# A change to a kernel

A Trainium2 kernel in Tile. Each change is traced through the code before it is run; then its result is given, and at the end why.

## The inputs

From the reference program:

~~~python
D_MODEL = 1024
BATCH = 1
SEQ = 512
DEPTH = 2
CHUNK = 64
N_A_LAYERS = DEPTH // 2
N_B_LAYERS = DEPTH - N_A_LAYERS
GMLP_BLOCK = 128
GMLP_WIDTH = D_MODEL
GMLP_GROUPS = 8
GMLP_GROUP_DIM = GMLP_WIDTH // GMLP_GROUPS
N_HEADS = 16
HEAD_DIM = D_MODEL // N_HEADS
LEFT_CHUNKS = 8
BAND = (LEFT_CHUNKS + 1) * CHUNK
PAD = LEFT_CHUNKS * CHUNK
REL_CLIP = 128
REL_SIZE = 2 * REL_CLIP + 1
D_FF = ((8 * D_MODEL // 3 + 127) // 128) * 128
CONV_WIDTH = 3
EPS = 1e-6
NEG_INF = -1e30
DEPTH_2 = 1
HEAD_DIM_2 = 64
FOX_HEADS = D_MODEL // 2 // HEAD_DIM_2
RWKV_HEADS = D_MODEL // 2 // HEAD_DIM_2
FOX_WIDTH = FOX_HEADS * HEAD_DIM_2
RWKV_WIDTH = RWKV_HEADS * HEAD_DIM_2
D_MIX = FOX_WIDTH + RWKV_WIDTH
Q_BLOCK = 128
RMS_EPS = 1e-6
LNX_EPS = 64e-5
DECAY_LORA = max(32, int(round(1.8 * D_MODEL ** 0.5 / 32)) * 32)
ICLR_LORA = max(32, int(round(1.8 * D_MODEL ** 0.5 / 32)) * 32)
GATE_LORA = max(32, int(round(0.6 * D_MODEL ** 0.8 / 32)) * 32)
FOX_COLS = sum(FOX_SPLITS)
def setup_inputs(seed=0):
    out = dict(first_inputs(seed))
    for name, value in second_inputs(seed + 1).items():
        if name != "x":
            out[name + "_2"] = value
    return out
def setup_inputs(seed=0):
    import zlib
    import numpy as np
    out = dict(_drawn_inputs(seed))
    spreads = {}
    factors = {'kv_norm_g': 3.061,
     'b_norm_g': 5.455,
     'norm1_g_2': 3.347,
     'fox_qn_g_2': 7.299,
     'fox_kn_g_2': 8.0,
     'fox_on_g_2': 18.885,
     'rw_decay_up_2': 8.0,
     'rw_a0_2': 3.077,
     'rw_iclr_up_2': 3.083,
     'rw_lnx_g_2': 21.804,
     'rw_lnx_b_2': 24.329,
     'final_g_2': 7.917,
     'norm2_g_2': 3.243}
    for name, (base, spread) in spreads.items():
        noise = np.random.default_rng([zlib.crc32(name.encode()), seed]).standard_normal(out[name].shape)
        drawn = base * np.exp(spread * noise) if base else spread * noise
        out[name] = __import__('jax').numpy.asarray(drawn.astype(out[name].dtype))
    for name, factor in factors.items():
        out[name] = (out[name] * factor).astype(out[name].dtype)
    return out
~~~

## The kernel

This version passes the check below. Parts that the changes do not touch are left out, as marked.

~~~python
# ... lines 1 to 4 stand in the diff
F32 = mybir.dt.float32
F32R = mybir.dt.float32r
BF16 = mybir.dt.bfloat16
I32 = mybir.dt.int32
AF = mybir.ActivationFunctionType
ALU = mybir.AluOpType
AX = mybir.AxisListType
PSUM = bass.MemoryType.PSUM
DRAM = bass.MemoryType.DRAM
S = 512
D = 1024
KD = D // 128
NT = S // 128
DFF = 2816
NEG = -1e30
class Builder:
    def __init__(self, tc, a, out):
        self.tc, self.nc, self.a, self.out = tc, tc.nc, a, out
        self.dbg = {}
        self.wsz = 2048
        self.rawb = 2
    def mark(self, name):
        pass
    def pool(self, **kw):
        if kw.get("space") is not DRAM:
            kw["reuse_waits"] = "tile"
        return self.tc.tile_pool(**kw)
    def t(self, name="t"):
        return self.tmp.tile([128, S], F32, name=name, tag="t")
    def op(self, dt=F32R, name="op"):
        return self.ops.tile([128, S], dt, name=name, tag="op")
    def split(self, src, name="sp", pool=None):
        nc = self.nc
        pool = pool or self.ops
        hi, lo = (pool.tile([128, S], F32R, name=name + x, tag="op") for x in "hl")
        nc.scalar.copy(hi, src)
        nc.vector.tensor_sub(lo, src, hi)
        return hi, lo
    def split_scaled(self, src, col, name="sg"):
        nc = self.nc
        hi, lo = self.op(name=name + "h"), self.op(name=name + "l")
        nc.scalar.activation(hi, src, AF.Copy, scale=col)
        nc.vector.scalar_tensor_tensor(lo, src, col, hi, op0=ALU.mult, op1=ALU.subtract)
        return hi, lo
    def weights(self, w, k0, nk, c0, cn, gain=None):
        nc = self.nc
        raw = self.wp.tile([128, self.wsz], F32, name="wraw", tag="wraw", bufs=self.rawb)
        hi = self.wp.tile([128, self.wsz], F32R, name="whi", tag="whi")
        lo = self.wp.tile([128, self.wsz], F32R, name="wlo", tag="wlo")
        n = nk * cn
        r3, h3, l3 = (x[:, :n].rearrange("p (k n) -> p k n", k=nk) for x in (raw, hi, lo))
        nc.sync.dma_start(r3, w[k0 * 128:(k0 + nk) * 128, c0:c0 + cn].rearrange("(k p) n -> p k n", p=128))
        if gain is None:
            nc.scalar.copy(hi[:, :n], raw[:, :n])
            nc.vector.tensor_sub(lo[:, :n], raw[:, :n], hi[:, :n])
        else:
            for k in range(nk):
                g = self.col(gain, k0 + k)
                nc.scalar.activation(h3[:, k], r3[:, k], AF.Copy, scale=g)
                nc.vector.scalar_tensor_tensor(l3[:, k], r3[:, k], g, h3[:, k], op0=ALU.mult, op1=ALU.subtract)
        return [(h3[:, k], l3[:, k]) for k in range(nk)]
    def ksplit(self, n, cn):
        out, k = [], 0
        while k < n:
            c = min(self.wsz // cn, n - k)
            out.append((k, c))
            k += c
        return out
    def dense(self, w, krow0, xs, c0, cn, evac, gw=512, gain=None):
        nc = self.nc
        nk = len(xs)
        g0 = 0
        while g0 < cn:
            gn = min(gw, cn - g0)
            nm = -(-gn // 128)
            ps = [self.ps.tile([128, S], F32, name="mm", tag="mm") for _ in range(nm)]
            for (k0, kn) in self.ksplit(nk, gn):
                wt = self.weights(w, krow0 + k0, kn, c0 + g0, gn, gain)
                for m in range(nm):
                    mc = min(128, gn - m * 128)
                    for k in range(kn):
                        wh, wl = wt[k]
                        xh, xl = xs[k0 + k]
                        cols = slice(m * 128, m * 128 + mc)
                        first, last = (k0 + k == 0), (k0 + k == nk - 1)
# ... lines 90 to 92 left out
                    if k0 + kn == nk:
                        evac(g0 // 128 + m, ps[m])
            g0 += gn
    def dense_tok(self, w, xs, c0, evac, gain=None):
        nc = self.nc
        nk = len(xs)
        ps = [self.ps.tile([128, 512], F32, name="mm", tag="mm") for _ in range(NT)]
        for (k0, kn) in self.ksplit(nk, 512):
            wt = self.weights(w, k0, kn, c0, 512, gain)
            for t in range(NT):
                tt = slice(t * 128, t * 128 + 128)
                for k in range(kn):
                    wh, wl = wt[k]
                    xh, xl = xs[k0 + k]
                    first, last = (k0 + k == 0), (k0 + k == nk - 1)
# ... lines 108 to 110 left out
                if k0 + kn == nk:
                    evac(t, ps[t])
# ... lines 113 to 128 left out
        ps = self.ps.tile([128, S], F32, name="rs", tag="rs", bufs=1)
        nc.tensor.matmul(ps, self.ones, acc, start=True, stop=True)
# ... lines 131 to 142 left out
    def residual(self, m, ps):
        nc = self.nc
        nc.vector.tensor_add(self.hT[m], ps, self.hT[m])
        self.sumsq(self.hT[m], self.acc, m == 0)
    def residual2(self, m, ps):
        self.residual(m, ps)
        self.sumsq2(m)
    def sumsq2(self, m):
# ... lines 151 to 154 left out
        nc.scalar.activation(sq, self.hT[m], AF.Square, scale=self.col("final_norm_g", m))
# ... lines 156 to 162 left out
    def setup(self, keep):
# ... lines 164 to 168 left out
        nc.gpsimd.affine_select(ident, ident, pattern=[[1, 128]], base=0, channel_multiplier=-1,
                                compare_op=ALU.is_equal, fill=0.0)
# ... lines 171 to 175 left out
        ps = self.ps.tile([128, S], F32, name="rp", tag="mm")
# ... lines 177 to 179 left out
    def params(self):
# ... lines 181 to 185 left out
        for n in ("a_norm_g", "a_v_norm_g", "kv_norm_g", "b_norm_g", "f_norm_g", "final_norm_g",
# ... lines 187 to 193 left out
        ps = self.ps.tile([128, S], F32, name="rp", tag="mm")
# ... lines 195 to 212 left out
        ps = self.ps.tile([128, S], F32, name="rp", tag="mm")
# ... lines 214 to 233 left out
    def col(self, n, k):
        r, _ = self.cols[n]
        return self.colt[:, r + k:r + k + 1]
    def x_dma(self, h):
        x = self.a["x"].rearrange("b s d -> (b s) d")
        v = [self.op(F32, "xin") for _ in range(NT)]
# ... lines 240 to 242 left out
    def load_x(self):
# ... lines 244 to 247 left out
        for m in range(KD):
# ... lines 249 to 253 left out
            self.xs0.append(self.split_scaled(ps, self.gain0[:, m:m + 1]))
            nc.scalar.copy(self.hT[m], ps)
    def gmlp(self):
# ... lines 257 to 264 left out
        v = [[None, None] for _ in range(NT)]
        vss = self.keep_rstd.tile([128, 2 * NT], F32, name="vss", tag="vss")
        for h in range(2):
            def ev(t, ps, h=h):
                v[t][h] = self.op(F32, "v")
                nc.scalar.activation(v[t][h], ps, AF.Gelu_apprx_tanh, scale=rcol[:, t:t + 1])
                j = self.t("jk")
                nc.vector.scalar_tensor_tensor(j, v[t][h], 1.0, v[t][h], op0=ALU.mult, op1=ALU.mult,
                                               accum_out=vss[:, 2 * t + h:2 * t + h + 1])
            self.dense_tok(w_in, xs, 1024 + 512 * h, ev)
# ... lines 275 to 295 left out
        def ev_u(m, ps):
# ... lines 297 to 305 left out
            nc.vector.scalar_tensor_tensor(s.rearrange("p (n i) -> p n i", n=NT),
                                           p2.rearrange("p (n i) -> p n i", n=NT), self.col("a_v_norm_g", m),
# ... lines 308 to 310 left out
            ys[m] = self.split(s, "y")
        self.dense(w_in, 0, xs, 0, 1024, ev_u)
        self.new_acc()
        self.dense(w_out, 0, ys, 0, 1024, self.residual)
# ... lines 315 to 325 left out
    def ffn(self, l):
# ... lines 327 to 332 left out
        def conv(r, ps):
# ... lines 334 to 337 left out
            nc.scalar.activation(y, y0, AF.Identity, scale=c(2), bias=c(3))
# ... lines 339 to 341 left out
        for h in range(2):
            acts = [None] * 11
            for m0, mn in ((0, 4), (4, 4), (8, 3)):
# ... lines 345 to 347 left out
                def ev_gate(m, ps):
# ... lines 349 to 351 left out
                    acts[m0 + m] = self.split(g, "ac")
                c0 = (h * 11 + m0) * 128
                self.dense(w_in, 0, xs, c0, mn * 128, ev_up)
                self.dense(w_in, 0, xs, DFF + c0, mn * 128, ev_gate)
# ... lines 356 to 359 left out
            else:
                self.new_acc()
                ev_dn = self.residual2 if l else self.residual
            self.dense(w_dn, h * 11, acts, 0, 1024, ev_dn)
    def rel_bias(self):
# ... lines 365 to 367 left out
        rev = self.t("rev")[:16, :384]
        nc.vector.memset(rev, 0.0)
        nc.vector.tensor_scalar(rev[:, 128:383], rb[:, 1:256][:, ::-1], rb[:, 256:257], None, op0=ALU.subtract)
        scr = self.dram.tile([16, 384], F32, name="relscr")
        nc.scalar.dma_start(scr, rev)
        sk = self.relsk = self.dram.tile([16, 128 * 512 + 512], F32, name="relsk")
        pitch = 128 * 512 + 512
        for m in range(8):
            nc.scalar.dma_start(
                bass.AP(tensor=sk.tensor, offset=sk.offset + 2 * m * pitch, ap=[[513, 128], [pitch, 2], [1, 383]]),
                bass.AP(tensor=scr.tensor, offset=scr.offset + 2 * m * 384, ap=[[0, 128], [384, 2], [1, 383]]))
    def rel_tile(self, m):
        nc, sk = self.nc, self.relsk
        pitch = 128 * 512 + 512
        T = self.misc.tile([128, 2, 256], F32, name="relT", tag="relT", bufs=2)
        nc.sync.dma_start(T, bass.AP(tensor=sk.tensor, offset=sk.offset + 2 * m * pitch + 127,
                                     ap=[[512, 128], [pitch, 2], [1, 256]]))
        nc.gpsimd.memset(T[0:64, :, 192:256], NEG)
        return T
    def attn_v(self):
        self.mark("attn_v")
        nc = self.nc
        self.xa = [self.split(self.hT[k]) for k in range(KD)]
        rstd = self.arstd = self.rstd_from(self.acc)
        rcol = self.rstd_cols(rstd)
        v = self.v = [[None, None] for _ in range(NT)]
        for h in range(2):
            def ev_v(t, ps, h=h):
                v[t][h] = self.op(F32, "v")
                nc.scalar.activation(v[t][h], ps, AF.Copy, scale=rcol[:, t:t + 1])
            self.dense_tok(self.a["w_kv"], self.xa, 1024 + 512 * h, ev_v, gain="kv_norm_g")
    def attn_qko(self):
        self.mark("attn_qk")
        tc, nc, a = self.tc, self.nc, self.a
# ... lines 402 to 426 stand in the diff
            if i == 0:
                T[m] = self.rel_tile(m)
            pS = self.ps2.tile([128, S], F32, name="pS", tag="pS")[:, :n * W].rearrange("p (j w) -> p j w", j=n)
            for x, j in enumerate(js):
                for y in range(2):
                    nc.tensor.matmul(pS[:, x], Q[m][j][y][:, i * 128:(i + 1) * 128], K[m][j][:, :W], start=y == 0, stop=y == 1)
            nc.vector.tensor_add(pS[:, :, W - b:], pS[:, :, W - b:], T[m][:, js[0]:js[0] + n, 256 - b:])
            st = self.misc.tile([128, 3, 2], F32, name="st", tag="st", bufs=8)
            nc.vector.tensor_reduce(st[:, 0, :n], pS, axis=AX.X, op=ALU.max, negate=True)
# ... lines 436 to 446 stand in the diff
                for k in range(i + 1):
                    c = slice(x * W + k * 128, x * W + k * 128 + 128)
                    nc.tensor.transpose(pT[:, c], P[:, x, k * 128:(k + 1) * 128], self.ident)
            t = self.t("PT")
            nc.scalar.copy(t[:, :len(js) * W], pT[:, :len(js) * W])
            for x, j in enumerate(js):
                PT[m, i, j] = t[:, x * W:x * W + W]
        def values(m, i):
            if i == 0:
                pO[m] = self.ps2.tile([128, S], F32, name="pO", tag="pO", bufs=1)
            for k in range(i + 1):
                for j in range(2):
                    c = (m % 4) * 128 + 64 * j
# ... lines 460 to 466 stand in the diff
            nc.tensor.matmul(ps, w[1], x[0], start=False, stop=k == KD - 1)
        def column(wt, m, evac):
            ps = self.ps.tile([128, S], F32, name="mm", tag="mm")
            c = slice(m % 2 * 128, m % 2 * 128 + 128)
# ... lines 471 to 481 stand in the diff
                    yield from column(k, m, ev_k)
                    if m % 2 and g < 3:
                        nk = wk(g + 1)
                    yield from column(q, m, ev_q)
                if g < 3:
                    nq = wq(g + 1)
# ... lines 488 to 527 stand in the diff
        self.sc = self.keep.tile([128, KD], F32, name="silc")
        r, k = self.cols["c_2"]
        nc.scalar.activation(self.sc, self.colt[:, r:r + k], AF.Silu)
    def ada_part(self, i):
        nc = self.nc
        w = self.a["ada_w_2"][0]
        acc = self.ada.tile([128, 512], F32, name="adaacc", tag="acc", bufs=1)
        for k in range(KD):
            t = self.ada.tile([128, 512], F32, name="adaw", tag="w", bufs=3)
            nc.sync.dma_start(t, w[k * 128:(k + 1) * 128, i * 512:(i + 1) * 512])
            if k == 0:
                nc.scalar.activation(acc, t, AF.Copy, scale=self.sc[:, 0:1])
            else:
                nc.scalar.activation(t, t, AF.Copy, scale=self.sc[:, k:k + 1])
                nc.gpsimd.tensor_add(acc, acc, t)
        ps = self.ps.tile([128, S], F32, name="adaT", tag="mm")
        for j in range(4):
            nc.tensor.transpose(ps[:, j * 128:(j + 1) * 128], acc[:, j * 128:(j + 1) * 128], self.ident)
        nc.vector.reduce_sum(self.mod[:, 4 * i:4 * i + 4], ps.rearrange("p (j k) -> p j k", j=4), axis=AX.X)
        r, _ = self.cols["ada_b_2"]
        nc.vector.tensor_add(self.mod[:, 4 * i:4 * i + 4], self.mod[:, 4 * i:4 * i + 4],
                             self.colt[:, r + 4 * i:r + 4 * i + 4])
    def gains(self, n, j):
        g = self.keep.tile([128, KD], F32, name=f"gain{j}")
        r, k = self.cols[n]
        self.nc.vector.scalar_tensor_tensor(g, self.mod[:, 8 * j:8 * j + 8], 1.0, self.colt[:, r:r + k],
                                            op0=ALU.add, op1=ALU.mult)
        return g
    RW0 = 2072
    E05 = 0.6065306597126334
    def final_norm1(self):
        self.mark("final_norm1")
        nc = self.nc
        e = 1e-6
        y, s1, n1, n2, r, s2, n3, n4 = (self.t(n) for n in ("rr", "s1", "n1", "n2", "r", "s2", "n3", "n4"))
# ... lines 563 to 569 left out
        f, _ = self.cols["final_norm_g"]
# ... lines 571 to 573 left out
        for k in range(KD):
            t = self.t("nm")
            nc.vector.scalar_tensor_tensor(t, self.hT[k], G[:, k:k + 1], y, op0=ALU.mult, op1=ALU.mult)
            hi, lo = self.op(name="nmh"), self.op(name="nml")
            nc.scalar.activation(hi, t, AF.Identity, bias=sh[:, k:k + 1])
            nc.vector.scalar_tensor_tensor(lo, t, sh[:, k:k + 1], hi, op0=ALU.add, op1=ALU.subtract)
            out.append((hi, lo))
        nc.vector.tensor_scalar(s2, p1, 1.0 / D, e, op0=ALU.mult, op1=ALU.add)
        self.newton_rsqrt(s2, r, n3, n4)
        for k in range(KD):
            nc.vector.scalar_tensor_tensor(self.hT[k], self.hT[k], self.col("final_norm_g", k), r,
                                           op0=ALU.mult, op1=ALU.mult)
        return out
    def consts2(self, pool):
# ... lines 588 to 597 left out
        nc.gpsimd.affine_select(self.mS, self.mS, pattern=[[1, 128]], base=0, channel_multiplier=-1,
                                compare_op=ALU.is_gt, fill=0.0)
        self.mSI = pool.tile([128, 3, 128], F32, name="mSI")
        nc.gpsimd.memset(self.mSI, 1.0)
        for i in range(2):
            nc.gpsimd.affine_select(self.mSI[:, i], self.mSI[:, i], pattern=[[1, 128]], base=0, channel_multiplier=-1,
                                    compare_op=ALU.is_ge, fill=0.0)
# ... lines 605 to 607 left out
        nc.gpsimd.affine_select(self.cmask, self.cmask, pattern=[[-1, 128]], base=0, channel_multiplier=1,
                                compare_op=ALU.is_ge, fill=NEG)
# ... lines 610 to 620 left out
        ps = self.ps.tile([128, S], F32, name="hs", tag=tag, bufs=2)
        self.nc.tensor.matmul(ps, self.blk, src, start=True, stop=True)
        return ps
    def mixed(self, i, ps, dst, n=128):
        nc = self.nc
        r, _ = self.cols["rw_mu_2"]
        nc.scalar.activation(dst[:n], ps[:n], AF.Copy, scale=self.cols2[:n, i:i + 1])
        nc.vector.scalar_tensor_tensor(dst[:n, 1:], ps[:n, :S - 1], self.colt[:n, r + i:r + i + 1], dst[:n, 1:],
                                       op0=ALU.mult, op1=ALU.add)
    def zdense(self, cols, evac):
        nc = self.nc
        w = self.a["w_in_2"][0].rearrange("(k p) n -> p k n", p=128)
        n = sum(c for _, c in cols)
        raw, hi, lo = (self.zw.tile([128, KD, 128], F32 if i == 0 else F32R, name=x, tag=x, bufs=2)
                       for i, x in enumerate(("zraw", "zhi", "zlo")))
        o = 0
        for c0, c in cols:
            nc.sync.dma_start(raw[:, :, o:o + c], w[:, :, c0:c0 + c])
            o += c
        nc.scalar.copy(hi[:, :, :n], raw[:, :, :n])
        nc.vector.tensor_sub(lo[:, :, :n], raw[:, :, :n], hi[:, :, :n])
        ps = self.ps.tile([128, S], F32, name="mm", tag="mm", bufs=2)
        for k in range(KD):
            xh, xl = self.xs[k]
            nc.tensor.matmul(ps[:n], hi[:, k, :n], xh, start=k == 0, stop=False)
            nc.tensor.matmul(ps[:n], hi[:, k, :n], xl, start=False, stop=False)
            nc.tensor.matmul(ps[:n], lo[:, k, :n], xh, start=False, stop=k == KD - 1)
        evac(ps)
    def rwkv_lora(self, R):
# ... lines 650 to 659 left out
        def ev(ps):
            wa = R.tile([128, S], F32, name="wa", tag="k")
            self.mixed(12, ps, wa)
            nc.scalar.activation(self.twd[0:64], wa[0:64], AF.Tanh)
            nc.scalar.copy(self.tad[64:128], wa[64:128])
# ... lines 665 to 673 left out
        self.zdense(((self.RW0 + 1536, 128),), ev)
        self.zdense(((self.RW0 + 1664, 128),), ev0)
        self.zdense(((self.RW0 + 1792, 32), (2048, 24)), ev1)
    def rwkv_pair(self, m, R):
        self.mark(f"rwkv_pair{m}")
        nc = self.nc
        sl = slice(m * 128, m * 128 + 128)
        col = lambda n: self.col(n, m)
        T = lambda n, b=1: R.tile([128, S], F32, name=n, tag=n, bufs=b)
# ... lines 683 to 685 left out
        ps = self.ps.tile([128, S], F32, name="lw", tag="rk", bufs=2)
        nc.tensor.matmul(ps, self.dup[:, sl], self.twd, start=True, stop=True)
        s = T("s", 2)
        nc.scalar.activation(s, ps, AF.Sigmoid, bias=col("rw_w0_2"))
        ps = self.ps.tile([128, S], F32, name="la", tag="rk", bufs=2)
        nc.tensor.matmul(ps, self.dup[:, sl], self.tad, start=True, stop=True)
        ah = T("ah", 2)
        nc.scalar.activation(ah, ps, AF.Sigmoid, bias=col("rw_a0_2"))
# ... lines 694 to 700 left out
        nc.scalar.activation(F, F, AF.Exp, scale=-self.E05)
# ... lines 702 to 704 left out
        nc.scalar.activation(Em, cs, AF.Exp, scale=self.E05)
        nc.scalar.activation(cs, cs, AF.Exp, scale=-self.E05)
        nc.scalar.activation(s, s, AF.Exp, scale=-self.E05)
# ... lines 708 to 711 left out
        nc.scalar.activation(kk, k, AF.Copy, scale=col("rw_k_k_2"))
# ... lines 713 to 727 left out
        for c in range(NT):
            cc = slice(c * 128, c * 128 + 128)
# ... lines 730 to 735 left out
        nc.scalar.activation(kn, ah, AF.Identity, scale=col("rw_k_a_2"), bias=self.cols2[:, 16 + m:17 + m])
# ... lines 737 to 743 left out
        nc.vector.scalar_tensor_tensor(rk, r, col("rw_r_k_2"), kn, op0=ALU.mult, op1=ALU.mult)
# ... lines 745 to 749 left out
    def solve(self, pool):
# ... lines 751 to 765 left out
        for o, src in ((0, X), (1, L)):
            for b in range(4):
                bb = slice(32 * b, 32 * b + 32)
                (nc.sync if b % 2 else nc.scalar).dma_start(self.xdr[:, bb, o, bb], src[bb])
    def rwkv_step_setup(self, W):
# ... lines 771 to 784 left out
        self.P = z("P", [128, 128], 4)
    def rwkv_unit(self, c, p, W):
# ... lines 787 to 789 left out
        cc = slice(c * 128, c * 128 + 128)
# ... lines 791 to 796 left out
        for j in range(2):
            r = slice(64 * j, 64 * j + 64)
            nc.sync.dma_start(pad[r, j], self.fd[p, c, r, 2:4])
        xx = W.tile([128, 2, 2, 128], F32, name="xx", tag="xx", bufs=2)
        h = slice(2 * p, 2 * p + 2)
# ... lines 802 to 809 left out
        nc.scalar.copy(Z, pz)
# ... lines 811 to 814 left out
        nc.scalar.copy(tm, pt)
# ... lines 816 to 825 left out
        for j in range(2):
# ... lines 827 to 832 left out
            G.append(g)
# ... lines 834 to 837 left out
        nc.scalar.copy(Z2, pz)
# ... lines 839 to 843 left out
        P = self.P[p]
# ... lines 845 to 847 left out
        if c:
            nc.tensor.matmul(pr, AT, P, start=False, stop=True)
        nc.scalar.copy(diag(Rp), pr.rearrange("p (j d) -> p j d", j=2))
# ... lines 851 to 860 left out
        py = bank("py", 1)[:, 0]
        if c:
            nc.tensor.matmul(py, P, RT, start=True, stop=False)
        for j in range(2):
            r = slice(64 * j, 64 * j + 64)
            nc.tensor.matmul(py[r], V[:, r], G[j][:, 1], start=c == 0, stop=False)
            nc.tensor.matmul(py[r], U[:, r], G[j][:, 0], start=False, stop=True)
        nc.scalar.copy(self.YT[p][:, cc], py)
        if c < NT - 1:
            if c == 0:
                nc.vector.scalar_tensor_tensor(P, pp, f, self.blk, op0=ALU.mult, op1=ALU.mult)
            else:
                nc.vector.tensor_add(P, pp, P)
                nc.vector.scalar_tensor_tensor(P, P, f, self.blk, op0=ALU.mult, op1=ALU.mult)
    def rwkv_out(self, m, W):
# ... lines 876 to 878 left out
        T = lambda n: W.tile([128, S], F32, name=n, tag=n, bufs=1)
# ... lines 880 to 888 left out
        nc.vector.scalar_tensor_tensor(d, d, self.col("rw_lnx_g_2", m), sv, op0=ALU.mult, op1=ALU.add)
        pg = self.ps.tile([128, S], F32, name="pgate", tag="rk", bufs=2)
        sl = slice(m * 128, m * 128 + 128)
        nc.tensor.matmul(pg, self.gup[0][:, sl], self.sgd[0], start=True, stop=False)
        nc.tensor.matmul(pg, self.gup[1][:32, sl], self.sgd[1][:32], start=False, stop=True)
        nc.vector.scalar_tensor_tensor(yt, d, self.col("rw_lnx_b_2", m), pg, op0=ALU.add, op1=ALU.mult)
        self.ys[4 + m] = yt
    def fox_gates(self, ps, R):
        nc, a = self.nc, self.a
        fb = self.z2.tile([128, 1], F32, name="fb")
        r = slice(32, 40)
# ... lines 900 to 906 left out
        nc.scalar.activation(e[r], e[r], AF.Exp, scale=-1.0)
        nc.scalar.activation(e[r], e[r], AF.Ln, bias=1.0)
        nc.vector.scalar_tensor_tensor(x[r], x[r], 0.0, e[r], op0=ALU.min, op1=ALU.subtract)
# ... lines 910 to 920 left out
    def fox_pair(self, m):
# ... lines 922 to 924 left out
        T = lambda n, b=1: self.fox.tile([128, S], F32, name=n, tag=n, bufs=b)
# ... lines 926 to 929 left out
        for i in range(2):
# ... lines 931 to 933 left out
            mix.append(t)
        def shift_mix(z, g, ps):
            d = T("d")
            nc.scalar.copy(z, ps)
# ... lines 938 to 941 left out
        def normed(z, dst, gcol):
# ... lines 943 to 947 left out
            for j in range(2):
                r = slice(64 * j, 64 * j + 64)
# ... lines 950 to 952 left out
        normed(zk, ka, self.col("fox_kn_g_2", m))
        self.zdense(((128 * m, 128),), lambda ps: nc.scalar.copy(zq, ps))
# ... lines 955 to 960 left out
        nc.scalar.copy(vn, pv)
# ... lines 962 to 964 left out
        for i in range(NT):
            W = (i + 1) * 128
            pO = self.ps.tile([128, 2, 128], F32, name="pO", tag="pO", bufs=1)
            st = self.z2.tile([128, 3, 2], F32, name="st", tag="st", bufs=8)
            for j in range(2):
# ... lines 970 to 972 left out
                nc.vector.tensor_reduce(st[:, 0, j:j + 1], pS[:, :W], axis=AX.X, op=ALU.max, negate=True)
                P = T("P", 2)
                nc.scalar.activation(P[:, :W], pS[:, :W], AF.Exp, bias=st[:, 0, j:j + 1], accum_out=st[:, 1, j:j + 1])
                pT = self.ps.tile([128, S], F32, name="pT", tag="pT", bufs=1)
                for k in range(i + 1):
                    nc.tensor.transpose(pT[:, k * 128:(k + 1) * 128], P[:, k * 128:(k + 1) * 128], self.ident)
                PT = T("PT", 2)
                nc.scalar.copy(PT[:, :W], pT[:, :W])
                for k in range(i + 1):
                    nc.tensor.matmul(pO[:, j], PT[:, k * 128:(k + 1) * 128], vn[:, k * 128:(k + 1) * 128],
                                     start=k == 0, stop=k == i)
            nc.vector.reciprocal(st[:, 2], st[:, 1])
            nc.vector.tensor_mul(ot[:, i], pO.rearrange("p a (b d) -> p (a b) d", b=2)[:, 0:4:3, :],
                                 st[:, 2, :, None].to_broadcast([128, 2, 64]))
# ... lines 987 to 998 left out
        nc.vector.scalar_tensor_tensor(y, pt, self.col("fox_on_g_2", m), sg, op0=ALU.mult, op1=ALU.mult)
    def mixing(self):
# ... lines 1001 to 1019 left out
        right = lambda n, b=1: rs.enter_context(self.pool(name=n, bufs=b, side=self.RIGHT))
        self.yy = right("yy")
        zs = ExitStack()
        zright = lambda n, b=1: zs.enter_context(self.pool(name=n, bufs=b, side=self.RIGHT))
        self.zw, self.z2, self.fox = zright("zw"), zright("z2"), zright("fox")
        self.ps = zs.enter_context(self.pool(name="zps", bufs=1, space=PSUM))
# ... lines 1026 to 1049 left out
        self.wsz = 1024
        with ExitStack() as ms:
# ... lines 1052 to 1054 left out
            with self.pool(name="xo", bufs=1) as xo, self.pool(name="mp", bufs=1) as self.mp, \
# ... lines 1056 to 1059 left out
                with self.pool(name="owp", bufs=2) as self.wp, self.pool(name="ysp", bufs=16) as ysp, \
# ... lines 1061 to 1064 left out
                    self.ys = [self.split(y, "ys", ysp) for y in self.ys]
# ... lines 1066 to 1068 left out
                    nc.scalar.copy(lg[:64], self.pr[:64])
                rs.close()
                self.xp = pool("xp", side=self.RIGHT)
                self.xt = [[self.xp.tile([128, D], F32R, name=f"xt{t}{c}") for c in "hl"] for t in range(NT)]
                self.mj = pool("mj", side=self.RIGHT)
# ... lines 1074 to 1083 left out
    def mix_out(self):
# ... lines 1085 to 1091 left out
        def ev(m, ps):
            nc.vector.scalar_tensor_tensor(self.hT[m], ps, self.mod[:, 16 + m:17 + m], self.hT[m], op0=ALU.mult, op1=ALU.add)
            if m == 0:
                nc.scalar.activation(self.acc, self.hT[m], AF.Square)
            else:
                sq = self.t("sq")
                nc.scalar.activation(sq, self.hT[m], AF.Square)
                (nc.vector if m == KD - 1 else nc.gpsimd).tensor_add(self.acc, self.acc, sq)
                router(m - 1)
            if m < 4:
                for i in (2 * m, 2 * m + 1):
                    if i < self.NER:
                        self.early[(i // 3, i % 3)] = self.piece(i // 3, i % 3, nc.scalar)
        self.dense(self.a["w_out_2"][0], 0, self.ys, 0, 1024, ev, gw=256)
# ... lines 1106 to 1110 left out
    def moe_consts(self):
        nc = self.nc
        M = self.mo
# ... lines 1114 to 1118 left out
        nc.gpsimd.affine_select(tr, tr, pattern=[[1, 128]], base=0, channel_multiplier=-1,
                                compare_op=ALU.is_gt, fill=0.0)
# ... lines 1121 to 1136 left out
        nc.vector.tensor_scalar(self.keyc[:, 1], self.keyc[:, 0], float(self.NSTAT), 0.0, op0=ALU.subtract, op1=ALU.min)
# ... lines 1138 to 1143 left out
        self.units = []
        for n, w in ((self.ONES, 1), (self.PAIRS, 2), (self.FOURS, 4)):
            r = sum(len(u) for u in self.units)
            self.units += [list(range(r + i, r + i + w)) for i in range(0, n, w)]
        nu = len(self.units)
        self.idx = M.tile([128, 64], I32, name="idx")
        self.wt = M.tile([128, nu], F32, name="wt")
# ... lines 1151 to 1187 left out
    def moe_prep(self, lg):
        self.mark("moe_prep")
        nc, a = self.nc, self.a
        Q = self.mq
# ... lines 1192 to 1197 left out
        rc = Q.tile([128, 5, NT], F32, name="rc")
        nc.vector.tensor_scalar(rc[:, 0], pn, 1.0 / D, 1e-6, op0=ALU.mult, op1=ALU.add)
        self.newton_rsqrt(rc[:, 0], rc[:, 1], rc[:, 2], rc[:, 3])
        z, sc, sel = (Q.tile([128, NT, 64], F32, name=n) for n in ("z", "sc", "sel"))
# ... lines 1202 to 1205 left out
        m8 = Q.tile([128, NT, 8, 8], F32, name="m8")
        gs, g8, gm = (Q.tile([128, NT, 8], F32, name=n) for n in ("gs", "g8", "gm"))
# ... lines 1208 to 1218 left out
        nc.vector.tensor_scalar(gm, gm, 1e30, None, op0=ALU.subtract)
# ... lines 1220 to 1228 left out
        maskb = Q.tile([128, NT, 64], BF16, name="maskb")
# ... lines 1230 to 1235 left out
        posu = Q.tile([128, NT, 64], F32, name="posu")
# ... lines 1237 to 1239 left out
        for t in range(NT):
            hn = Q.tile([128, D], F32, name="hn", tag="hn", bufs=4)
            for h in range(2):
# ... lines 1243 to 1246 left out
                c = slice(h * 512, (h + 1) * 512)
                nc.scalar.activation(hn[:, c], ph, AF.Copy, scale=rc[:, 1, t:t + 1])
                nc.gpsimd.tensor_add(hn[:, c], hn[:, c], self.shb[:, c])
            nc.scalar.copy(self.xt[t][0], hn)
# ... lines 1251 to 1254 left out
        ws = Q.tile([128, 2, NT], F32, name="ws")
# ... lines 1256 to 1260 left out
        nc.scalar.copy(vals[:, :, :n, 1], wts[:, :, :n])
        nc.vector.tensor_sub(vals[:, :, :n, 2], wts[:, :, :n], vals[:, :, :n, 1])
        for b in range(n // 2):
            r = slice(2 * b, 2 * b + 2)
            self.slots(oh[b], vals[:, :, r], 2, 128, self.idx[:, r], self.wt[:, r])
# ... lines 1266 to 1274 left out
        key = Q.tile([64, 66], F32, name="key")
        nc.vector.tensor_copy(key[:, 65:66], pc[:64, 64:65])
        nc.vector.scalar_tensor_tensor(key[:, 0:65], pc[:64], 64.0, self.keyc[:64, 0], op0=ALU.mult, op1=ALU.subtract)
        rank = Q.tile([64, 1], F32, name="rank")
        perm = Q.tile([64, 64], F32, name="perm")
# ... lines 1280 to 1283 left out
        nc.scalar.copy(mT[:64], pm[:64])
        nc.scalar.copy(wT[:64], pw[:64])
# ... lines 1286 to 1295 left out
        nc.scalar.copy(vals[:, :, n:, 1], pw[:, :, n:])
        nc.vector.tensor_sub(vals[:, :, n:, 2], pw[:, :, n:], vals[:, :, n:, 1])
        for t in range(NT):
            xr = Q.tile([128, D], F32, name="xr", tag="hn", bufs=4)
            for h in range(2):
# ... lines 1301 to 1303 left out
                nc.scalar.copy(xr[:, h * 512:(h + 1) * 512], ph)
            nc.sync.dma_start(self.racc[0][t * 128:(t + 1) * 128], xr)
    def overflow_list(self):
        nc = self.nc
        M = self.mx
# ... lines 1309 to 1319 left out
        col = M.tile([128, 3], F32, name="ovcol", bufs=1)
        d = self.my.tile([128, 3, 128], F32, name="ovd", tag="y", bufs=3)
        bc = lambda t: t[:, None, :].to_broadcast([128, 4, 64])
        for i, src in enumerate((bc(self.eid[:, 0]), bc(self.slot[:, 0:64]), self.thr)):
            nc.vector.scalar_tensor_tensor(v, c, self.pcol, src, op0=ALU.is_equal, op1=ALU.mult, accum_out=col[:, i:i + 1])
            nc.vector.tensor_scalar(d[:, i], self.ident, col[:, i:i + 1], None, op0=ALU.mult)
# ... lines 1326 to 1331 left out
    def overflow(self):
        self.mark("overflow")
        tc, nc = self.tc, self.nc
        M = self.mo
        why = "made on the chip from counts: within these bounds by construction"
        load = lambda ap, hi: nc.values_load(ap, min_val=0, max_val=hi, skip_runtime_bounds_check_because=why)
        n = load(self.novf[0:1, 0:1], 127)
        with tc.For_i(0, n, 1) as i:
# ... lines 1340 to 1342 left out
            nc.vector.tensor_scalar(p4, self.pos[:, :, bass.ds(r, 1)], self.ovoff[:, bass.ds(i, 1)], None, op0=ALU.subtract)
# ... lines 1344 to 1346 left out
            wt = M.tile([128, 1], F32, name="ovwt")
            oh = self.onehot(p4, 1, 128)
            self.slots(oh, v4, 1, 128, idx, wt)
            job = dict(wt=wt, caps=[(0, 128, idx)], c0=0, parts=[(0, 128)], whole=False, down=False)
            job["raw"] = [[self.piece(bass.ds(e, 1), i) for i in range(3)]]
# ... lines 1352 to 1365 left out
    def slots(self, oh, vals, n, w, idx, wt):
# ... lines 1367 to 1373 left out
        if u == 1:
            sv = self.xp.tile([128, 2, 2], F32, name="svt", tag="svt", bufs=2)
            nc.vector.tensor_copy(sv[:, :n], pt[:, :n, 1:3])
            nc.vector.tensor_add(wt, sv[:, :n, 0], sv[:, :n, 1])
# ... lines 1378 to 1385 left out
        nc.vector.reduce_sum(wt, sv[:, :, :u], axis=AX.XY)
    def batch_slots(self, b):
        rs = self.units[2 * b] + self.units[2 * b + 1]
        n, r = len(rs), slice(rs[0], rs[-1] + 1)
        u = slice(2 * b, 2 * b + 2)
        oh = self.oh[b] = self.onehot(self.pos[:, :, r], n, 256 // n)
        self.slots(oh, self.vals[:, :, r], n, 256 // n, self.idx[:, r], self.wt[:, u])
    def raw(self):
        return self.er.tile([128, 2048], F32, name="er", tag="er")
    def piece(self, e, i, eng=None):
        nc, a = self.nc, self.a
        eng = eng or nc.sync
        if e is None:
# ... lines 1399 to 1403 left out
        if i < 2:
            r = self.raw().rearrange("p (k n) -> p k n", k=4)
            for w, c in ((wg, 0), (wu, 256)):
                eng.dma_start(r[:, :, c:c + 256], at(w, slice(i * 512, i * 512 + 512)).rearrange("(k p) n -> p k n", p=128))
        else:
            r = self.raw().rearrange("p (k n) -> p k n", k=2)
            eng.dma_start(r, at(wd, slice(0, 256)).rearrange("(k p) n -> p k n", p=128))
        return r
    def wsplit(self, r, pool_lo=False):
        nc = self.nc
        hi = self.eh.tile([128, 512], F32R, name="eh", tag="eh")
        lo = self.eh.tile([128, 512], F32R, name="el", tag="el")
        nc.scalar.copy(hi, r)
        if pool_lo:
            nc.gpsimd.tensor_sub(lo, r, hi)
        else:
            nc.vector.tensor_sub(lo, r, hi)
        return hi, lo
    def split_gu(self, job):
        job["gu"] = [[] for _ in job["raw"]]
        for k in range(KD):
            for gu, raw in zip(job["gu"], job["raw"]):
                gu.append(self.wsplit(raw[k // 4][:, k % 4]))
    def split_down(self, job):
        job["dn"] = [[] for _ in job["raw"]]
        for h in range(2):
            for k in range(2):
                for dn, raw in zip(job["dn"], job["raw"]):
                    dn.append(self.wsplit(raw[2][:, k, h * 512:h * 512 + 512]))
    def rows(self, rhs, h, whole):
# ... lines 1434 to 1436 left out
        if not whole:
            x.append(self.my.tile([128, 4, 256], F32R, name="xl", tag="xl", bufs=3))
        for q in range(2):
            for i in range(len(x)):
# ... lines 1441 to 1448 left out
                if i == 0:
                    nc.scalar.copy(dst, px[:, :, :n])
# ... lines 1451 to 1453 left out
    def gate_up(self, job):
# ... lines 1455 to 1457 left out
        for k in range(KD):
            x = [x[:, k % 4] for x in job["xs"][k // 4]]
            for i, (x, w) in enumerate(((x[0], None),) if whole else ((x[0], 0), (x[0], 1), (x[1], 0))):
                for j, (b, n) in enumerate(job["parts"]):
                    c = job["c0"] + b
                    nc.tensor.matmul(pg[b:b + n], x[:, c:c + n],
                                     job["raw"][j][k // 4][:, k % 4] if whole else job["gu"][j][k][w],
# ... lines 1465 to 1467 left out
        if job["wt"] is None:
            nc.vector.tensor_mul(sg, pg[:, 256:512], sg)
        else:
            nc.vector.scalar_tensor_tensor(sg, pg[:, 256:512], job["wt"], sg, op0=ALU.mult, op1=ALU.mult)
    def hidden(self, job):
# ... lines 1473 to 1476 left out
        if job["down"]:
            h = self.mj.tile([128, 2, 128], F32, name="hh", tag="hh", bufs=2)
            nc.scalar.copy(h, ph)
            job["h"] = [h]
        else:
            hh, hl = job["h"] = [self.mj.tile([128, 2, 128], F32R, name="h" + n, tag="h" + n, bufs=2) for n in "hl"]
            nc.scalar.copy(hh, ph)
            nc.vector.tensor_sub(hl, ph, hh)
    def down(self, job):
# ... lines 1486 to 1489 left out
        for h in range(2):
            c = slice(h * 512, h * 512 + 512)
            py = self.psy.tile([128, 512], F32, name="py", tag="py")
            for k in range(2):
                for i, (x, w) in enumerate(((hs[0], None),) if whole else ((hs[0], 0), (hs[0], 1), (hs[1], 0))):
                    for j, (b, n) in enumerate(job["parts"]):
                        nc.tensor.matmul(py[b:b + n], x[:, k, b:b + n],
                                         job["raw"][j][2][:, k, c] if whole else job["dn"][j][2 * h + k][w],
# ... lines 1498 to 1509 left out
    def moe(self):
# ... lines 1511 to 1515 left out
        nu = len(self.units)
        first = dict(S=0, P=self.ONES // 2, Q=(self.ONES + self.PAIRS // 2) // 2)
        order = []
        for b in self.ORDER.split():
# ... lines 1520 to 1524 left out
        def start(n):
# ... lines 1526 to 1528 left out
            if isinstance(u, str):
# ... lines 1530 to 1532 left out
                jobs[u] = dict(wt=None, caps=[(0, 128, self.tid[:, t:t + 1])], parts=[(0, 128)], c0=128 * (t % 2), raw=self.shw, whole=False, down=True)
# ... lines 1534 to 1537 left out
            rs = self.units[u]
            w = 128 // len(rs)
            es = []
            for r in rs:
                if r < self.NSTAT:
                    es.append(r)
                else:
                    e = nc.values_load(self.eidi[0:1, r:r + 1], engines=[mybir.EngineType.SP], min_val=0,
                                       max_val=self.NE - 1, skip_runtime_bounds_check_because=why)
                    es.append(bass.ds(e, 1))
            raw = [[None] * 3 for _ in rs]
            whole = len(rs) > 1 or u < self.WHOLE
            for i in range(3):
                for j, e in enumerate(es):
                    raw[j][i] = self.early[(rs[j], i)] if (rs[j], i) in self.early else self.piece(e, i)
            jobs[u] = dict(whole=whole, down=whole, wt=self.wt[:, u:u + 1], c0=128 * (u % 2), raw=raw,
                           parts=[(w * j, w) for j in range(len(rs))], caps=[(w * j, caps[r], self.idx[:, r:r + 1]) for j, r in enumerate(rs)])
        def gather(n, h):
# ... lines 1556 to 1563 left out
            xs[n] = xs.get(n, []) + [self.rows(rhs, h, jobs[u]["whole"])]
# ... lines 1565 to 1591 left out
        for t in range(NT):
            if t % 2 == 0:
                r = self.raw()
            self.sum1.append(r[:, t % 2 * D:(t % 2 + 1) * D])
# ... lines 1596 to 1600 left out
    def finish(self):
        self.mark("finish")
        nc = self.nc
        self.fgb = self.raw()[:, :D]
        nc.sync.dma_start(self.fgb, self.a["final_g_2"][None, :].to_broadcast([128, D]))
        out = self.out.rearrange("b s d -> (b s) d")
        for t in range(NT):
            r = self.raw()[:, :D]
            j = self.my.tile([128, D], F32, name="rj", tag="y", bufs=3)
            rows = slice(t * 128, t * 128 + 128)
            (nc.sync if t % 2 == 0 else nc.scalar).dma_start(r, self.racc[0][rows])
            nc.vector.tensor_add(r, r, self.sum1[t])
            st = self.mj.tile([128, 4], F32, name="fst", tag="fst", bufs=4)
            nc.scalar.activation(j, r, AF.Square, accum_out=st[:, 0:1])
            nc.vector.tensor_scalar(st[:, 0:1], st[:, 0:1], 1.0 / D, 1e-6, op0=ALU.mult, op1=ALU.add)
            self.newton_rsqrt(st[:, 0:1], st[:, 1:2], st[:, 2:3], st[:, 3:4])
            nc.vector.scalar_tensor_tensor(r, r, st[:, 1:2], self.fgb, op0=ALU.mult, op1=ALU.mult)
            nc.sync.dma_start(out[rows], r)
    def build(self, only=None):
# ... lines 1620 to 1626 left out
        self.hpg = self.pool(name="hp", bufs=1, side=self.RIGHT)
        self.hp = self.hpg.__enter__()
        self.hT = [self.hp.tile([128, S], F32, name=f"hT{m}") for m in range(KD)]
        self.rstg = self.pool(name="rst", bufs=2, side=self.RIGHT)
        self.keep_rstd = self.rstg.__enter__()
        with self.pool(name="wp", bufs=2) as self.wp, self.pool(name="ops", bufs=38) as self.ops, \
                self.pool(name="tmp", bufs=9) as self.tmp, self.pool(name="ada", bufs=1) as self.ada:
            with self.pool(name="ps", bufs=5, space=PSUM) as self.ps:
                self.setup(keep)
                if only is None or "first" in only:
# ... lines 1637 to 1643 left out
            if only is None or "first" in only:
# ... lines 1645 to 1650 left out
            with self.pool(name="ps", bufs=5, space=PSUM) as self.ps:
                if only is None or "first" in only:
# ... lines 1653 to 1673 left out
def kernel(**inputs):
    import numpy as np
    import concourse.bacc as bacc
    from concourse.bass_utils import run_bass_kernel_spmd
# ... lines 1678 to 1688 left out
~~~

## The check

Each version is built for the chip and then run in the instruction-level simulator with its race detector on. The run must end, and the outputs must be finite and agree with the reference within bounds. A version can fail by a data race, a semaphore race, a deadlock, NaN or inf, wrong values, a read of memory that it has not written, or a refusal by the build. The simulator fills memory that was never written with NaN and refuses most reads of bytes that still belong to an earlier tile. Tile gives a tile its slot at its first write; tiles of one tag take their slots in the order in which the code first writes them, while other ready work may be reordered; a deadlock over slots is found when the kernel is built. The race detector takes semaphore waits and drains, with what follows from them, as order. Queue order serves between TensorE's matmuls and transposes, except in the row-tile case below; on another engine it does not order a compute instruction's write after an earlier compute instruction's read, whatever the distance. It also counts as data races, when nothing orders them, two engines on one PSUM bank and 32-partition quadrant, reads included; two matmuls from different row tiles of one tiling mode into one bank and quadrant; and two Pool instructions in which different Q7 cores both read or both write the same 16 partitions, the cores being counted from each operand's start partition. A wait on an engine's compute instruction covers its earlier compute instructions. Most reads of SBUF or PSUM bytes last written under another tensor's name are refused, padding included.

## Change 1, to the kernel above

~~~diff
--- before.py
+++ after.py
@@ -1,4 +1,5 @@
 from contextlib import ExitStack
+import collections
 import concourse.bass as bass
 import concourse.tile as tile
 from concourse import mybir
@@ -402,25 +403,51 @@
         rstd = self.arstd
         os_ = [None] * KD
         K, Q, T, PT, pO = {}, {}, {}, {}, {}
+        side = collections.deque()
+        def flush(n=1000):
+            while side and n:
+                side.popleft()()
+                n -= 1
+        def halves(j):
+            return [slice(64 * x, 64 * x + 64) for x in (j, 1 - j)]
         def ev_k(m, ps):
             k = self.t("k")
             nc.vector.tensor_mul(k, ps, rstd)
             K[m] = [self.misc.tile([128, S], F32R, name=f"ks{j}", tag=f"ks{j}", bufs=2) for j in range(2)]
             for j in range(2):
-                r, o = (slice(64 * x, 64 * x + 64) for x in (j, 1 - j))
+                r, o = halves(j)
                 nc.scalar.copy(K[m][j][r], k[r])
                 nc.vector.tensor_sub(K[m][j][o], k[r], K[m][j][r])
         def ev_q(m, ps):
             q = self.t("q")
             nc.vector.scalar_tensor_tensor(q, ps, 0.125, rstd, op0=ALU.mult, op1=ALU.mult)
             Q[m] = [[self.misc.tile([128, S], F32R, name=f"q{n}{j}", tag=f"q{n}{j}", bufs=2) for n in "hl"] for j in range(2)]
+            def parts(j, x):
+                hi, lo = Q[m][j]
+                r = halves(j)[0]
+                nc.scalar.copy(hi[x], q[r])
+                nc.vector.tensor_sub(lo[x], q[r], hi[r])
             for j in range(2):
-                r, o = (slice(64 * x, 64 * x + 64) for x in (j, 1 - j))
-                hi, lo = Q[m][j]
-                for x in (r, o):
-                    nc.scalar.copy(hi[x], q[r])
-                    nc.vector.tensor_sub(lo[x], q[r], hi[r])
-        def probs(m, i, js):
+                for x in halves(j):
+                    side.append(lambda j=j, x=x: parts(j, x))
+        def weights(w, k0, nk, c0, cn, gain=None):
+            raw = self.wp.tile([128, self.wsz], F32, name="wraw", tag="wraw", bufs=self.rawb)
+            hi = self.wp.tile([128, self.wsz], F32R, name="whi", tag="whi")
+            lo = self.wp.tile([128, self.wsz], F32R, name="wlo", tag="wlo")
+            r3, h3, l3 = (x[:, :nk * cn].rearrange("p (k n) -> p k n", k=nk) for x in (raw, hi, lo))
+            nc.sync.dma_start(r3, w[k0 * 128:(k0 + nk) * 128, c0:c0 + cn].rearrange("(k p) n -> p k n", p=128))
+            def part(k):
+                if gain is None:
+                    nc.scalar.copy(h3[:, k], r3[:, k])
+                    nc.vector.tensor_sub(l3[:, k], r3[:, k], h3[:, k])
+                else:
+                    g = self.col(gain, k0 + k)
+                    nc.scalar.activation(h3[:, k], r3[:, k], AF.Copy, scale=g)
+                    nc.vector.scalar_tensor_tensor(l3[:, k], r3[:, k], g, h3[:, k], op0=ALU.mult, op1=ALU.subtract)
+            for k in range(nk):
+                side.append(lambda k=k: part(k))
+            return [(h3[:, k], l3[:, k]) for k in range(nk)]
+        def scores(m, i, js):
             W = (i + 1) * 128
             b = min(W, 256)
             n = len(js)
@@ -436,11 +463,13 @@
             P = self.t("P")[:, :n * W].rearrange("p (j w) -> p j w", j=n)
             for x in range(n):
                 nc.scalar.activation(P[:, x], pS[:, x], AF.Exp, bias=st[:, 0, x:x + 1], accum_out=st[:, 1, x:x + 1])
+            return P, st
+        def probs(m, i, js, P, st):
+            n = len(js)
             nc.vector.reciprocal(st[:, 2, :n], st[:, 1, :n])
             for x in range(n):
                 nc.vector.tensor_scalar(P[:, x], P[:, x], st[:, 2, x:x + 1], None, op0=ALU.mult)
-            return P
-        def transposed(m, i, js, P):
+        def transposed(m, i, js, P, st):
             W = (i + 1) * 128
             pT = self.ps2.tile([128, S], F32, name="pT", tag="pT")
             for x in range(len(js)):
@@ -460,7 +489,9 @@
                     nc.tensor.matmul(pO[m][64 * j:64 * j + 64, i * 128:(i + 1) * 128], self.v[k][m // 4][:, c:c + 64],
                                      PT[m, i, j][:, k * 128:(k + 1) * 128], start=k == 0, stop=k == i)
             if i == NT - 1:
-                os_[m] = self.split(pO[m], "ao")
+                def ev():
+                    os_[m] = self.split(pO[m], "ao")
+                side.appendleft(ev)
         def three(ps, w, x, k):
             nc.tensor.matmul(ps, w[0], x[0], start=k == 0, stop=False)
             nc.tensor.matmul(ps, w[0], x[1], start=False, stop=False)
@@ -471,11 +502,12 @@
             for k in range(KD):
                 three(ps, [w[:, c] for w in wt[k]], self.xa[k], k)
                 yield
-            evac(m, ps)
+            side.appendleft(lambda: evac(m, ps))
         def projections():
-            wk = lambda g: self.weights(a["w_kv"], 0, KD, 256 * g, 256, "kv_norm_g")
-            wq = lambda g: self.weights(a["b_w_q"][0], 0, KD, 256 * g, 256, "b_norm_g")
+            wk = lambda g: weights(a["w_kv"], 0, KD, 256 * g, 256, "kv_norm_g")
+            wq = lambda g: weights(a["b_w_q"][0], 0, KD, 256 * g, 256, "b_norm_g")
             nk, nq = wk(0), wq(0)
+            flush()
             for g in range(KD // 2):
                 k, q = nk, nq
                 for m in (2 * g, 2 * g + 1):
@@ -488,40 +520,59 @@
             self.mark("attn_o")
             self.new_acc()
             gw = 384
+            w = {}
+            def get(g0, k0):
+                if g0 < 1024:
+                    w[g0, k0] = weights(a["b_w_o"][0], k0, 4, g0, min(gw, 1024 - g0))
+            get(0, 0)
+            get(0, 4)
             for g0 in range(0, 1024, gw):
                 n = min(gw, 1024 - g0) // 128
                 ps = [self.ps.tile([128, S], F32, name="mm", tag="mm") for _ in range(n)]
                 for k0 in range(0, KD, 4):
-                    w = self.weights(a["b_w_o"][0], k0, 4, g0, n * 128)
                     for k in range(4):
                         while os_[k0 + k] is None:
                             yield
                         for m in range(n):
-                            three(ps[m], [x[:, m * 128:m * 128 + 128] for x in w[k]], os_[k0 + k], k0 + k)
+                            three(ps[m], [x[:, m * 128:m * 128 + 128] for x in w[g0, k0][k]], os_[k0 + k], k0 + k)
                             yield
+                    get(g0 + gw, k0)
                 for m in range(n):
-                    self.residual(g0 // 128 + m, ps[m])
+                    side.append(lambda g0=g0, m=m, p=ps[m]: self.residual(g0 // 128 + m, p))
         work = projections()
         def fill(n):
             for _ in range(n):
                 next(work, None)
         units = [(m, i, js) for m in range(KD) for i in range(NT) for js in (((0, 1),) if i < 2 else ((0,), (1,)))]
         P = {}
-        with tc.manual_schedule(engines={mybir.EngineType.PE}):
-            fill(16 + self.AHEAD)
+        E = mybir.EngineType
+        with tc.manual_schedule(engines={E.PE, E.DVE, E.Activation}):
+            fill(16)
+            flush(1)
+            fill(1)
+            flush()
+            fill(self.AHEAD)
             for n in range(len(units) + 2):
+                r = n % 6
                 if n < len(units):
-                    P[n] = probs(*units[n])
-                fill(self.FILL[n % 6])
+                    P[n] = scores(*units[n])
+                fill(self.FILL[r])
+                flush(self.SIDE[r])
+                if n < len(units):
+                    probs(*units[n], *P[n])
                 if 0 < n <= len(units):
-                    transposed(*units[n - 1], P.pop(n - 1))
-                fill(self.FILL[6 + n % 6])
+                    transposed(*units[n - 1], *P.pop(n - 1))
+                fill(self.FILL[6 + r])
+                flush(self.SIDE[6 + r])
                 if n > 1 and units[n - 2][2][-1] == 1:
                     values(*units[n - 2][:2])
+            flush()
             for _ in work:
-                pass
-    AHEAD = 6
+                flush(1)
+            flush()
+    AHEAD = 5
     FILL = (2, 2, 1, 2, 1, 2, 1, 1, 1, 1, 1, 1)
+    SIDE = (1, 1, 1, 1, 1, 1, 2, 2, 2, 2, 2, 2)
     def ada_begin(self):
         nc = self.nc
         self.mod = self.keep.tile([128, 48], F32, name="mod")
~~~

### Trace

1. The hunks in order.
- Import of `collections`.
- `side` deque, `flush`, `halves`. `ev_q` now queues four `parts` writing the Q tiles (tags `qh0`, `ql0`, `qh1`, `ql1`, bufs=2). A local `weights` queues one `part` per k for `whi`/`wlo`.
- `probs` is divided into `scores` (pS, `st`, P with Exp) and `probs` (reciprocal, scaling). `transposed` takes `st` as an unused argument.
- `values` queues the split of `pO[m]` at the left of `side`.
- `column` queues `evac` at the left. `projections` flushes after `wk(0), wq(0)`.
- The attn_o part prefetches `w[g0, k0]` and queues `residual`.
- The driver puts PE, DVE and Activation under `manual_schedule`, with AHEAD 5 and a new `SIDE`.

2. Names and operands. `E.DVE` and `E.Activation` are fresh aliases. `P[n]` is a tuple `(P, st)`, unpacked by `*P[n]` and `*P.pop(n - 1)`, which matches both signatures. The lambdas bind `j`, `x`, `k`, `g0`, `m` by default; `lambda: evac(m, ps)` closes over `column`'s own frame, which ends there. `parts` uses the same Scalar and Vector operands as the removed loop. These close.

3. What deferral changes: the writes of Q and of the weights are now emitted only when `flush` pops them. A reader emitted earlier in the code has no write before it. So every reader needs a count of pops against its writer's place in the queue.

4. Start-up. The first `next` runs `nk, nq = wk(0), wq(0)` and `flush()`, so all 16 parts are emitted before the first `three`. Each `next` emits one `three` call and yields. `fill(16)` covers K0 (steps 1-8) and Q0 (steps 9-16). The resume at step 9 does `side.appendleft(lambda: evac(m, ps))` for K0. `flush(1)` emits `ev_k(0)`. `fill(1)` is step 17: it queues `ev_q(0)` and emits K1, k=0. `flush()` pops `ev_q(0)`, which appends four parts, and the same loop pops those. `fill(self.AHEAD)` gives steps 18-22. `side` is empty, and K0 and Q0 are whole for unit 0.

5. First six units, with FILL (2,2,1,2,1,2) then ones, and SIDE ones then twos.
- n=0: steps 23, 24 end K1. `flush(1)` finds nothing. Step 25 resumes the K1 column: `ev_k(1)` goes left, then `nk = wk(g + 1)` appends 8 parts, then Q1 k=0. `flush(2)`: `ev_k(1)`, wk part 0.
- n=1: steps 26-28; three pops: wk parts 1-3.
- n=2: steps 29, 30; wk parts 4-6.
- n=3: steps 31, 32 end Q1; `flush(1)`: wk part 7. Step 33 resumes: `ev_q(1)` goes left, `nq = wq(g + 1)` appends 8 parts, and K2 k=0 is emitted, reading `nk`. All eight wk parts are already out, so that read closes. `flush(2)`: `ev_q(1)`, then wq part 0.
- When `ev_q(1)` ran it called `side.append(lambda j=j, x=x: parts(j, x))` four times. `side` then held wq parts 0-7 with the four Q parts behind them.
- n=4: steps 34, 35; wq parts 1-3.
- n=5: steps 36-38; wq parts 4-6.

6. Unit n=6 is `(1, 0, (0, 1))`. The loop body begins with `P[n] = scores(*units[n])`, before any fill or flush of that trip. At that point `side` is [wq part 7, Q part, Q part, Q part, Q part]. Does anything else pop between n=5's last flush and this call? n=5 ends with `if n > 1 and units[n - 2][2][-1] == 1: values(...)`; unit 3 has js (1,)? Units of m=0 are n=0 (i=0), 1 (i=1), 2 (i=2, j=0), 3 (i=2, j=1), 4, 5, so n=5 does call `values(0, 2)`. That call is not i == NT - 1 and neither pops nor pushes. So none of the four `parts` for m=1 has been emitted.

7. `scores(1, 0, (0, 1))` emits `nc.tensor.matmul(pS[:, x], Q[m][j][y][:, i * 128:(i + 1) * 128], K[m][j][:, :W], ...)` with Q[1]. The key exists because `ev_q(1)` ran, and the tiles were made there by `tile()`, but a tile gets its slot at its first write, and no write has been emitted. All of `Q[1][0]` and `Q[1][1]` is read unwritten. In the earlier form `ev_q` wrote all eight halves at once, so this read is newly exposed.

8. Recount as a check. Ahead of the Q parts in the queue stand `ev_k(1)`, 8 wk, `ev_q(1)`, 8 wq: 18 pops. The loop offers 3 per trip, 18 in six trips, but the first flush of n=0 is spent on an empty deque, leaving 17. Even without the waste the four Q parts would still be waiting. The finding does not hang on an off-by-one.

9. Could reordering help? PE, DVE and Activation are listed in `manual_schedule`, and in any case a read traced before its tile's first write has no producer to wait for. No line restores the order.

10. The attn_o section. Step 129 is the resume after Q7: it queues `ev_q(7)`, then runs `get(0, 0)` and `get(0, 4)`, which append their parts to `side`. The next code reaches `while os_[k0 + k] is None`. `os_[0]` was queued at n=7 by `values(0, 3)` via `appendleft` and popped long before, since step 129 falls near n=40. So `three(ps[m], [... for x in w[g0, k0][k]], ...)` runs in the same `next`, with no `flush` between. It reads `whi`/`wlo` tiles whose parts are all still queued. This is a second unwritten read of the same kind, later in the code. The initial `flush()` in `projections` has no counterpart here.

11. Remaining places. `K[1]` is written by `ev_k(1)` directly, at n=0, before n=6, so it closes. `st` is allocated per unit with bufs=8 and used for two trips, which closes. The deferred `pO[m]` split sits left in `side`: `values(0, 3)` at n=7 pushes it, and the next pO first write is `values(1, 0)` at n=8, after n=8's flushes; it closes on that count. Splitting scores from `probs` leaves P written before its scaling, and `transposed` still reads after that.

12. Weighing. Step 7's read is met first and holds on every schedule, being a matter of trace order; step 10's is the same fault later. No race or slot cycle has to occur for it. A builder that reports the unallocated tile in other words, or a wait on a slot never given, is the main doubt about the class. The forecast is a read of memory not yet written, at the scores matmul for m=1.

Verdict before the run: it reads memory that it has not written, or goes out of bounds (chance of passing: 4 in 100).

### Result

The version read memory that it had not written, or went out of bounds.

~~~text
RuntimeError: Attempt to read data for sbuf tensor qh0_4411 (id: 580) accessed memory that's uninitialized
~~~

## Trying a fix

Steps 5 to 8 found this fault: `qh0_4411` is the `qh0` tile that `scores(1, 0, (0, 1))` reads while all four `parts` wait behind the wq parts. Step 10 names the same slip in attn_o. A repair must empty `side` before each first reader; the counts in `SIDE` alone guarantee nothing.

~~~diff
--- before.py
+++ after.py
@@ -453,4 +453,5 @@
             n = len(js)
             if i == 0:
+                flush()
                 T[m] = self.rel_tile(m)
             pS = self.ps2.tile([128, S], F32, name="pS", tag="pS")[:, :n * W].rearrange("p (j w) -> p j w", j=n)
@@ -513,8 +514,10 @@
                 for m in (2 * g, 2 * g + 1):
                     yield from column(k, m, ev_k)
+                    flush()
                     if m % 2 and g < 3:
                         nk = wk(g + 1)
                     yield from column(q, m, ev_q)
                 if g < 3:
+                    flush()
                     nq = wq(g + 1)
             self.mark("attn_o")
@@ -528,4 +531,5 @@
             get(0, 4)
             for g0 in range(0, 1024, gw):
+                flush()
                 n = min(gw, 1024 - g0) // 128
                 ps = [self.ps.tile([128, S], F32, name="mm", tag="mm") for _ in range(n)]
~~~

Q is whole before each `scores` with i == 0, wk parts before the next K column, wq parts before the next Q column, and attn_o weights before each group. The last flush also emits residuals before the next group takes `mm` tiles. Every flush only moves writes earlier, behind producers already emitted. The remaining risk is a slot cycle over `mm`, `t` or `op`, whose pool sizes for this section are partly left out; a pass is likely. Chance of passing: 82 in 100.

The patched version passed the check.

The run confirms that the patched version passes; it was not run on a chip. No hunk was tested alone. The patch cures the fault but orders more than needed. "A repair must empty `side` before each first reader" is false: that reader's own parts suffice. It gives up some overlap, such as deferring the first two attn_o groups' `residual` calls. "The counts in `SIDE` alone guarantee nothing" is false too: the order of fills and flushes is fixed, and in step 5 those counts emit all eight wk parts before step 33 reads them. What they cannot mend is attn_o, where `get` and the first `three` stand in one `next`. For the weights, the two flushes in the `g` loop mend no fault that the trace found: in step 5's count the wk parts are out at n=3, and wq part 7 is popped at n=6 before step 41.

## Why change 1 failed

The deciding rule, that a read must follow a write of its bytes, comes from the check. Before the change, `ev_q` and `self.weights` wrote their tiles in place. A chip would be harmed too (not run): matmuls would multiply stale SBUF. The Trainium skill's architecture page says that engines synchronise only through semaphores; here no earlier write exists to wait on.

The trace in hindsight. The forecast was right, by the real cause. Steps 5 to 7 decided it; recounted, the 17 pops and the remaining queue of one wq part and four Q parts hold.

Step 7, "All of `Q[1][0]` and `Q[1][1]` is read unwritten": false. With i=0 the read covers columns 0 to 127 of each tile.

Step 11, "used for two trips": false. `st` is last read in `probs` of its own trip; `transposed` ignores it.

Step 10's second fault holds by the code (no run showed it): step 129 falls in n=39, and no flush stands between `get(0, 0)` and `three`. In the patched version the `flush()` at the top of the `g0` loop stands there.

Step 12's doubt about class is settled.

To carry over. When writes move into a queue that is drained a few entries at a time, count the pops before each reader, including pops spent on an empty queue and entries that a popped closure appends at the back.
